# Re-pacing the background work of the expert-choice and gate-building phase: steps per hidden unit, and one idle step fewer per token tile in the three choose generators

A Trainium2 kernel in raw Bass, reviewed for correctness before it was run.

## The reference

~~~python
import jax, jax.numpy as jnp
from jax import lax
import numpy as np
D_MODEL = 1024
BATCH = 1
SEQ = 512
DEPTH = 1
MIX_WIDTH = D_MODEL
RET_HEADS = 4
RET_DK = MIX_WIDTH // (2 * RET_HEADS)
RET_DV = MIX_WIDTH // (2 * RET_HEADS)
RET_WIDTH = RET_HEADS * RET_DV
RET_CHUNK = 128
DIFF_HEADS = 4
DIFF_DQK = MIX_WIDTH // (4 * DIFF_HEADS)
DIFF_DV = 2 * DIFF_DQK
DIFF_WIDTH = DIFF_HEADS * DIFF_DV
Q_BLOCK = 128
IN_SPLITS = [RET_HEADS * RET_DK, RET_HEADS * RET_DK, RET_WIDTH, RET_WIDTH,
             DIFF_HEADS * 2 * DIFF_DQK, DIFF_HEADS * 2 * DIFF_DQK, DIFF_WIDTH]
IN_COLS = sum(IN_SPLITS)
IN_OFFSETS = [int(o) for o in np.cumsum(IN_SPLITS)[:-1]]
PEER_HEADS = 8
PEER_TOPK = 16
N_KEYS = 128
N_EXPERTS = N_KEYS * N_KEYS
PEER_DQ = 256
PEER_TOKEN_BLOCK = 128
RMS_EPS = 1e-6
NEG_INF = -1e30
def rmsnorm(x, g=None):
    xf = x.astype(jnp.float32)
    y = xf * lax.rsqrt(jnp.mean(xf * xf, axis=-1, keepdims=True) + RMS_EPS)
    if g is not None:
        y = y * g.astype(jnp.float32)
    return y.astype(x.dtype)
def lambda_init(layer_idx):
    return 0.8 - 0.6 * float(np.exp(-0.3 * layer_idx))
def retention(q, k, v):
    B, T, H, dk = q.shape
    dv = v.shape[-1]
    C = RET_CHUNK
    N = T // C
    log_gamma = jnp.log1p(-jnp.exp2(-5.0 - jnp.arange(H, dtype=jnp.float32)))
    def chunks(a):
        return a.astype(jnp.float32).reshape(B, N, C, H, a.shape[-1]).transpose(1, 0, 3, 2, 4)
    qc, kc, vc = chunks(q), chunks(k) * (dk ** -0.5), chunks(v)
    idx = jnp.arange(C, dtype=jnp.float32)
    rel = idx[:, None] - idx[None, :]
    intra = jnp.where(rel >= 0, jnp.exp(log_gamma[:, None, None] * jnp.maximum(rel, 0.0)), 0.0)
    cross = jnp.exp(log_gamma[:, None] * (idx + 1.0))
    kdec = jnp.exp(log_gamma[:, None] * (C - 1.0 - idx))
    cdec = jnp.exp(log_gamma * C)
    def step(S, inp):
        qi, ki, vi = inp
        o = jnp.einsum('bhij,bhjv->bhiv', jnp.einsum('bhid,bhjd->bhij', qi, ki) * intra[None], vi)
        o = o + jnp.einsum('bhid,bhdv->bhiv', qi, S) * cross[None, :, :, None]
        S = S * cdec[None, :, None, None] + jnp.einsum('bhjd,bhjv->bhdv', ki * kdec[None, :, :, None], vi)
        return S, o
    S0 = jnp.zeros((B, H, dk, dv), jnp.float32)
    _, o = lax.scan(step, S0, (qc, kc, vc))
    return o.transpose(1, 0, 3, 2, 4).reshape(B, T, H, dv)
def alibi_slopes(n_heads):
    return jnp.exp2(-8.0 * (jnp.arange(n_heads, dtype=jnp.float32) + 1.0) / n_heads)
def diff_attention(q, k, v, lam):
    B, T, H, _, d = q.shape
    dv = v.shape[-1]
    C = Q_BLOCK
    N = T // C
    qb = (q.astype(jnp.float32) * (d ** -0.5)).reshape(B, N, C, H, 2, d).transpose(1, 0, 3, 4, 2, 5)
    kt = k.astype(jnp.float32).transpose(0, 2, 3, 1, 4)
    vt = v.astype(jnp.float32).transpose(0, 2, 1, 3)
    slopes = alibi_slopes(H)
    kpos = jnp.arange(T)
    def block(args):
        qi, start = args
        qpos = start + jnp.arange(C)
        dist = (qpos[:, None] - kpos[None, :]).astype(jnp.float32)
        bias = jnp.where(dist >= 0, -slopes[:, None, None] * dist, NEG_INF)
        s = jnp.einsum('bhpid,bhpjd->bhpij', qi, kt) + bias[None, :, None]
        p = jax.nn.softmax(s, axis=-1)
        a = p[:, :, 0] - lam * p[:, :, 1]
        return jnp.einsum('bhij,bhjv->bhiv', a, vt)
    o = lax.map(block, (qb, jnp.arange(N) * C))
    return o.transpose(1, 0, 3, 2, 4).reshape(B, T, H, dv)
def peer(xn, wq, subkeys, u, v):
    B, T, D = xn.shape
    xt = xn.reshape(-1, PEER_TOKEN_BLOCK, D)
    K = PEER_TOPK
    def block(xb):
        t = xb.shape[0]
        q = (xb @ wq).reshape(t, PEER_HEADS, 2, PEER_DQ // 2)
        s = jnp.einsum('thpd,hpkd->thpk', q, subkeys).astype(jnp.float32)
        s_top, i_top = lax.top_k(s, K)
        cand = (s_top[:, :, 0, :, None] + s_top[:, :, 1, None, :]).reshape(t, PEER_HEADS, K * K)
        c_top, c_idx = lax.top_k(cand, K)
        i1 = jnp.take_along_axis(i_top[:, :, 0], c_idx // K, axis=-1)
        i2 = jnp.take_along_axis(i_top[:, :, 1], c_idx % K, axis=-1)
        e = i1 * N_KEYS + i2
        g = jax.nn.softmax(c_top, axis=-1)
        ue = jnp.take(u, e, axis=0)
        ve = jnp.take(v, e, axis=0)
        act = jax.nn.gelu(jnp.einsum('thkd,td->thk', ue, xb).astype(jnp.float32), approximate=False)
        return jnp.einsum('thk,thkd->td', (g * act).astype(xb.dtype), ve)
    return lax.map(block, xt).reshape(B, T, D)
def first_inputs(seed: int = 0) -> dict:
    key = jax.random.key(seed)
    ks = jax.random.split(key, 13)
    f = jnp.float32
    x = jax.random.normal(ks[0], (BATCH, SEQ, D_MODEL), f)
    norm_mix_g = 1.0 + 0.02 * jax.random.normal(ks[1], (DEPTH, D_MODEL), f)
    w_in = jax.random.normal(ks[2], (DEPTH, D_MODEL, IN_COLS), f) * D_MODEL ** -0.5
    diff_lambda = 0.1 * jax.random.normal(ks[3], (DEPTH, 4, DIFF_DQK), f)
    diff_subln_g = 1.0 + 0.02 * jax.random.normal(ks[4], (DEPTH, DIFF_DV), f)
    w_out = jax.random.normal(ks[5], (DEPTH, MIX_WIDTH, D_MODEL), f) * MIX_WIDTH ** -0.5
    norm_ffn_g = 1.0 + 0.02 * jax.random.normal(ks[6], (DEPTH, D_MODEL), f)
    peer_wq = jax.random.normal(ks[7], (DEPTH, D_MODEL, PEER_HEADS * PEER_DQ), f) * D_MODEL ** -0.5
    peer_subkeys = jax.random.normal(ks[8], (DEPTH, PEER_HEADS, 2, N_KEYS, PEER_DQ // 2), f) * (PEER_DQ // 2) ** -0.5
    peer_u = jax.random.normal(ks[9], (DEPTH, N_EXPERTS, D_MODEL), f) * D_MODEL ** -0.5
    peer_v = jax.random.normal(ks[10], (DEPTH, N_EXPERTS, D_MODEL), f) * PEER_TOPK ** -0.5
    final_norm_g = 1.0 + 0.02 * jax.random.normal(ks[11], (D_MODEL,), f)
    return {"x": x, "norm_mix_g": norm_mix_g, "w_in": w_in, "diff_lambda": diff_lambda,
            "diff_subln_g": diff_subln_g, "w_out": w_out, "norm_ffn_g": norm_ffn_g,
            "peer_wq": peer_wq, "peer_subkeys": peer_subkeys, "peer_u": peer_u,
            "peer_v": peer_v, "final_norm_g": final_norm_g}
def first_block(x, norm_mix_g, w_in, diff_lambda, diff_subln_g, w_out, norm_ffn_g,
              peer_wq, peer_subkeys, peer_u, peer_v, final_norm_g):
    B, T, D = x.shape
    for l in range(DEPTH):
        h = rmsnorm(x, norm_mix_g[l])
        proj = h @ w_in[l]
        rq, rk, rv, rg, dq, dk, dv = jnp.split(proj, IN_OFFSETS, axis=-1)
        ry = retention(rq.reshape(B, T, RET_HEADS, RET_DK), rk.reshape(B, T, RET_HEADS, RET_DK),
                       rv.reshape(B, T, RET_HEADS, RET_DV))
        ry = rmsnorm(ry).reshape(B, T, RET_WIDTH)
        ret_out = (jax.nn.silu(rg.astype(jnp.float32)) * ry).astype(x.dtype)
        li = lambda_init(l)
        lp = diff_lambda[l].astype(jnp.float32)
        lam = jnp.exp(jnp.sum(lp[0] * lp[1])) - jnp.exp(jnp.sum(lp[2] * lp[3])) + li
        dy = diff_attention(dq.reshape(B, T, DIFF_HEADS, 2, DIFF_DQK), dk.reshape(B, T, DIFF_HEADS, 2, DIFF_DQK),
                            dv.reshape(B, T, DIFF_HEADS, DIFF_DV), lam)
        diff_out = (rmsnorm(dy, diff_subln_g[l]) * (1.0 - li)).reshape(B, T, DIFF_WIDTH).astype(x.dtype)
        x = x + jnp.concatenate([ret_out, diff_out], axis=-1) @ w_out[l]
        x = x + peer(rmsnorm(x, norm_ffn_g[l]), peer_wq[l], peer_subkeys[l], peer_u[l], peer_v[l])
    return rmsnorm(x, final_norm_g)
CHUNK = 64
EPS = 1e-6
N_HEADS_A = 8
N_KV_A = 2
HEAD_DIM = 64
ROT_DIM = HEAD_DIM // 4
ROPE_THETA = 500000.0
N_IDX_HEADS = 8
IDX_DIM = 32
IDX_ROT_DIM = IDX_DIM // 4
TOPK_MAX = 256
WIDTH_A = N_HEADS_A * HEAD_DIM
POOL_WINDOWS = (2, 4, 8, 16)
N_POOL_GROUPS = 4
POOL_GROUP_DIM = 128
WIDTH_B = N_POOL_GROUPS * POOL_GROUP_DIM
N_BRANCHES = 2
SPLIT_SIZES = (
    WIDTH_A,
    N_KV_A * HEAD_DIM,
    N_KV_A * HEAD_DIM,
    N_IDX_HEADS * IDX_DIM,
    IDX_DIM,
    N_IDX_HEADS,
    WIDTH_A,
    WIDTH_B,
    WIDTH_B,
    N_BRANCHES * D_MODEL,
)
D_IN = int(sum(SPLIT_SIZES))
SPLIT_POINTS = [int(s) for s in np.cumsum(SPLIT_SIZES)[:-1]]
def rms_norm(t, g):
    tf = t.astype(jnp.float32)
    tf = tf * lax.rsqrt(jnp.mean(tf * tf, axis=-1, keepdims=True) + EPS)
    return (tf * g.astype(jnp.float32)).astype(t.dtype)
def rope_tables(positions, rot_dim):
    half = rot_dim // 2
    inv_freq = ROPE_THETA ** (-jnp.arange(half, dtype=jnp.float32) / half)
    ang = positions.astype(jnp.float32)[..., None] * inv_freq
    return jnp.cos(ang), jnp.sin(ang)
def apply_partial_rope(t, cos, sin):
    half = cos.shape[-1]
    tf = t.astype(jnp.float32)
    c = cos[:, :, None, :]
    s = sin[:, :, None, :]
    t1 = tf[..., :half]
    t2 = tf[..., half:2 * half]
    out = jnp.concatenate([t1 * c - t2 * s, t1 * s + t2 * c, tf[..., 2 * half:]], axis=-1)
    return out.astype(t.dtype)
def dsa_attention(q, k, v, qi, ki, wi, k_sel):
    B, S = q.shape[0], q.shape[1]
    n_blocks = S // Q_BLOCK
    rep = N_HEADS_A // N_KV_A
    key_chunk = jnp.arange(S) // CHUNK
    scale = HEAD_DIM ** -0.5
    def block(i):
        start = i * Q_BLOCK
        qb = lax.dynamic_slice_in_dim(q, start, Q_BLOCK, axis=1)
        qib = lax.dynamic_slice_in_dim(qi, start, Q_BLOCK, axis=1)
        wib = lax.dynamic_slice_in_dim(wi, start, Q_BLOCK, axis=1)
        q_chunk = (start + jnp.arange(Q_BLOCK)) // CHUNK
        allowed = key_chunk[None, :] <= q_chunk[:, None]
        logits = jnp.einsum('bqhd,bsd->bqhs', qib, ki)
        iscore = jnp.einsum('bqhs,bqh->bqs', jax.nn.relu(logits), wib).astype(jnp.float32)
        iscore = jnp.where(allowed[None], iscore, -jnp.inf)
        _, idx = lax.top_k(iscore, k_sel)
        valid = key_chunk[idx] <= q_chunk[None, :, None]
        kg = jax.vmap(lambda kb, ib: kb[ib])(k, idx)
        vg = jax.vmap(lambda vb, ib: vb[ib])(v, idx)
        qg = qb.reshape(B, Q_BLOCK, N_KV_A, rep, HEAD_DIM)
        s = jnp.einsum('bqgrd,bqkgd->bqgrk', qg, kg).astype(jnp.float32) * scale
        s = jnp.where(valid[:, :, None, None, :], s, -jnp.inf)
        p = jax.nn.softmax(s, axis=-1).astype(v.dtype)
        o = jnp.einsum('bqgrk,bqkgd->bqgrd', p, vg)
        return o.reshape(B, Q_BLOCK, N_HEADS_A * HEAD_DIM)
    out = lax.map(block, jnp.arange(n_blocks))
    return out.transpose(1, 0, 2, 3).reshape(B, S, N_HEADS_A * HEAD_DIM)
def multiscale_pool(u, pool_w, pool_scale):
    B, S = u.shape[0], u.shape[1]
    ug = u.astype(jnp.float32).reshape(B, S, N_POOL_GROUPS, POOL_GROUP_DIM)
    cs = jnp.cumsum(ug, axis=1)
    t = jnp.arange(S)
    outs = []
    for g, w in enumerate(POOL_WINDOWS):
        c = cs[:, :, g]
        lagged = jnp.pad(c, ((0, 0), (w, 0), (0, 0)))[:, :S]
        count = jnp.minimum(t + 1, w).astype(jnp.float32)[None, :, None]
        outs.append((c - lagged) / count - ug[:, :, g])
    pooled = jnp.stack(outs, axis=2).astype(u.dtype)
    mixed = jnp.einsum('bsgc,gcd->bsgd', pooled, pool_w)
    return mixed.reshape(B, S, WIDTH_B) * pool_scale
def second_inputs(seed: int = 0) -> dict:
    key = jax.random.key(seed)
    ks = jax.random.split(key, 13)
    f32 = jnp.float32
    x = jax.random.normal(ks[0], (BATCH, SEQ, D_MODEL), f32)
    offsets = jax.random.randint(ks[1], (BATCH, 1), 0, 100000, dtype=jnp.int32)
    positions = (jnp.arange(SEQ, dtype=jnp.int32)[None, :] + offsets).astype(jnp.int32)
    norm_g = 1.0 + 0.02 * jax.random.normal(ks[2], (DEPTH, D_MODEL), f32)
    w_in = jax.random.normal(ks[3], (DEPTH, D_MODEL, D_IN), f32) * D_MODEL ** -0.5
    merge_bias = 0.02 * jax.random.normal(ks[4], (DEPTH, N_BRANCHES, D_MODEL), f32)
    q_norm_g = 1.0 + 0.02 * jax.random.normal(ks[5], (DEPTH, HEAD_DIM), f32)
    k_norm_g = 1.0 + 0.02 * jax.random.normal(ks[6], (DEPTH, HEAD_DIM), f32)
    pool_w = jax.random.normal(ks[7], (DEPTH, N_POOL_GROUPS, POOL_GROUP_DIM, POOL_GROUP_DIM), f32) * POOL_GROUP_DIM ** -0.5
    pool_scale = 1.0 + 0.1 * jax.random.normal(ks[8], (DEPTH, WIDTH_B), f32)
    w_branch_a = jax.random.normal(ks[9], (DEPTH, WIDTH_A, D_MODEL), f32) * WIDTH_A ** -0.5
    w_branch_b = jax.random.normal(ks[10], (DEPTH, WIDTH_B, D_MODEL), f32) * WIDTH_B ** -0.5
    w_out = jax.random.normal(ks[11], (DEPTH, D_MODEL, D_MODEL), f32) * D_MODEL ** -0.5
    return {"x": x, "positions": positions, "norm_g": norm_g, "w_in": w_in,
            "merge_bias": merge_bias, "q_norm_g": q_norm_g, "k_norm_g": k_norm_g,
            "pool_w": pool_w, "pool_scale": pool_scale, "w_branch_a": w_branch_a,
            "w_branch_b": w_branch_b, "w_out": w_out}
def second_block(x, positions, norm_g, w_in, merge_bias, q_norm_g, k_norm_g, pool_w, pool_scale,
              w_branch_a, w_branch_b, w_out):
    B, S = x.shape[0], x.shape[1]
    k_sel = min(TOPK_MAX, S // 4)
    cos_a, sin_a = rope_tables(positions, ROT_DIM)
    cos_i, sin_i = rope_tables(positions, IDX_ROT_DIM)
    for layer in range(DEPTH):
        h = rms_norm(x, norm_g[layer])
        proj = h @ w_in[layer]
        q, k, v, qi, ki, wi, z_a, u_b, z_b, gates = jnp.split(proj, SPLIT_POINTS, axis=-1)
        q = q.reshape(B, S, N_HEADS_A, HEAD_DIM)
        k = k.reshape(B, S, N_KV_A, HEAD_DIM)
        v = v.reshape(B, S, N_KV_A, HEAD_DIM)
        q = apply_partial_rope(rms_norm(q, q_norm_g[layer]), cos_a, sin_a)
        k = apply_partial_rope(rms_norm(k, k_norm_g[layer]), cos_a, sin_a)
        qi = apply_partial_rope(qi.reshape(B, S, N_IDX_HEADS, IDX_DIM), cos_i, sin_i) * (IDX_DIM ** -0.5)
        ki = apply_partial_rope(ki[:, :, None, :], cos_i, sin_i)[:, :, 0, :]
        wi = wi * (N_IDX_HEADS ** -0.5)
        a = dsa_attention(q, k, v, qi, ki, wi, k_sel) * jax.nn.silu(z_a)
        b = multiscale_pool(u_b, pool_w[layer], pool_scale[layer]) * jax.nn.silu(z_b)
        g = jax.nn.sigmoid(gates.reshape(B, S, N_BRANCHES, D_MODEL) + merge_bias[layer])
        y = g[:, :, 0] * (a @ w_branch_a[layer]) + g[:, :, 1] * (b @ w_branch_b[layer])
        x = x + y @ w_out[layer]
    return x
def setup_inputs(seed=0):
    out = dict(first_inputs(seed))
    for name, value in second_inputs(seed + 1).items():
        if name != "x":
            out[name + "_2"] = value
    return out
def reference(
    x, norm_mix_g, w_in, diff_lambda, diff_subln_g, w_out, norm_ffn_g, peer_wq, peer_subkeys,
    peer_u, peer_v, final_norm_g, positions_2, norm_g_2, w_in_2, merge_bias_2, q_norm_g_2,
    k_norm_g_2, pool_w_2, pool_scale_2, w_branch_a_2, w_branch_b_2, w_out_2,
):
    x = first_block(
        x, norm_mix_g, w_in, diff_lambda, diff_subln_g, w_out, norm_ffn_g, peer_wq,
        peer_subkeys, peer_u, peer_v, final_norm_g,
    )
    return second_block(
        x, positions_2, norm_g_2, w_in_2, merge_bias_2, q_norm_g_2, k_norm_g_2, pool_w_2,
        pool_scale_2, w_branch_a_2, w_branch_b_2, w_out_2,
    )
_drawn_inputs = setup_inputs
def setup_inputs(seed=0):
    import zlib
    import numpy as np
    out = dict(_drawn_inputs(seed))
    spreads = {}
    factors = {'diff_lambda': 6.481,
     'diff_subln_g': 3.642,
     'norm_ffn_g': 3.312,
     'norm_g_2': 5.734,
     'merge_bias_2': 8.0,
     'q_norm_g_2': 8.0,
     'k_norm_g_2': 8.0}
    for name, (base, spread) in spreads.items():
        noise = np.random.default_rng([zlib.crc32(name.encode()), seed]).standard_normal(out[name].shape)
        drawn = base * np.exp(spread * noise) if base else spread * noise
        out[name] = __import__('jax').numpy.asarray(drawn.astype(out[name].dtype))
    for name, factor in factors.items():
        out[name] = (out[name] * factor).astype(out[name].dtype)
    return out
~~~

## The kernel before

This version passed the check below.

Parts that the change does not touch are left out, as marked.

~~~python
from concourse import mybir
import concourse.bass as bass
import numpy as np
F32 = mybir.dt.float32
F32R = mybir.dt.float32r
F16 = mybir.dt.float16
I32 = mybir.dt.int32
U32 = mybir.dt.uint32
ALU = mybir.AluOpType
ACT = mybir.ActivationFunctionType
AX_X = mybir.AxisListType.X
P = 128
T = 512
D = 1024
TT = T // P
KT = D // P
BANK = 512
RMS_EPS = 1e-6
NEG = -1e30
RET_HEADS, RET_D = 4, 128
DIFF_HEADS, DIFF_DQK, DIFF_DV = 4, 64, 128
LAMBDA_INIT = 0.8 - 0.6 * float(np.exp(-0.3 * 0))
PEER_HEADS, PEER_TOPK, N_KEYS = 8, 16, 128
HK = PEER_HEADS * PEER_TOPK
HP = PEER_HEADS * 2
A_HEADS, KV_HEADS, HEAD_DIM = 8, 2, 64
IDX_HEADS, IDX_DIM = 8, 32
K_SEL = min(256, T // 4)
ROPE_THETA = 500000.0
POOL_WINDOWS = (2, 4, 8, 16)
class Lane:
# ... lines 32 to 45 left out
    def settle(self, n=None):
        self.wait_ge(self.own, self.steps if n is None else n)
class Region:
    def __init__(self, nc, start):
# ... lines 50 to 55 left out
def semaphores(nc, names):
    return [nc.alloc_semaphore(name) for name in names.split()]
# ... lines 58 to 122 left out
class WeightStream:
    ROWS, RAW, PAIRS = 2, 3, 3
    BYTES = ROWS * BANK * 4 * (RAW + 2 * PAIRS)
# ... lines 126 to 133 left out
    def add(self, name, weights, columns, token_major, n_banks=4, first_row=0):
# ... lines 135 to 138 left out
        for k in range(0, tiles, rows):
            k = (k + first_row) % tiles
            before = self.multiplied_after[-1] if self.chunks else 0
            self.chunks.append((view[:, k:k + rows, :], rows, width))
            self.multiplied_after.append(before + n_banks)
# ... lines 144 to 149 left out
class Machine:
    def __init__(self, nc, dram):
# ... lines 152 to 158 left out
        self.bank = [nc.alloc_psum_tensor(f"bank{i}", [P, BANK], F32) for i in range(8)]
# ... lines 160 to 234 left out
def project_tensor(m, name, data, data_ready, banks, freed, between=None):
# ... lines 236 to 238 left out
    for c in range(g.chunk, g.end):
        weight_high, weight_low = st.part(st.high[c % st.PAIRS], c), st.part(st.low[c % st.PAIRS], c)
        pe.wait_ge(s.weights_low, c + 1)
        for i, b in enumerate(banks):
            if c == g.chunk:
                m.await_bank(b)
            for r in range(g.rows):
                k = (c - g.chunk) * g.rows + r
                if i == 0:
                    pe.wait_ge(*data_ready(k))
                part = slice(i * P, i * P + P if g.token_major else min(i * P + P, g.width))
                if g.token_major:
                    left = (high[:, k, part], low[:, k, part])
                    right = (weight_high[:, r, 0:g.width], weight_low[:, r, 0:g.width])
                    out = m.bank[b][:, 0:g.width]
                else:
                    left = (weight_high[:, r, part], weight_low[:, r, part])
                    right = (high[:, k, :], low[:, k, :])
# ... lines 257 to 286 left out
NORM_X, NORM_DIFF, NORM_RET, NORM_FFN, NORM_LAST, NORM_KV, NORM_Q = (1, 2), 3, 4, (5, 6), (7, 8, 9, 10), 11, 12
# ... lines 288 to 323 left out
DIFF_ITEMS = [(h, t) for h in range(DIFF_HEADS) for t in range(TT)]
EVICTED_ACT = {"diff_q": 0, "diff_k": 4, "diff_v": 8, "ret_q": 10, "ret_k": 12, "ret_v": 14, "ret_gate": 16}
EVICTED_DVE = {"diff_k": 0, "diff_v": 4, "ret_q": 6, "ret_k": 8, "ret_v": 10}
# ... lines 327 to 464 left out
def mixing_scalar(m, keep, b):
# ... lines 466 to 514 left out
    def head_squares(first, h):
        sums = keep.head_scale[:, 4 * first:4 * first + 16]
        for t in range(TT):
# ... lines 518 to 520 left out
            act.engine.activation(b.junk[:, :], head, ACT.Square, accum_out=sums[:, 4 * t + h:4 * t + h + 1]).then_inc(
                s.ret_squared if first else s.diff_squared, 1)
            squared[first] += 1
    def attention():
# ... lines 525 to 558 left out
    for name in ("ret_q", "ret_k", "ret_v"):
        project_scalar(m, name, lambda: next(attending, None))
        for i in (1, 3):
            out = b.token[name] if name == "ret_v" else b.feature[name]
            evict(name, i, out[:, i, :], m.bank[i][:, :])
    def retention():
# ... lines 565 to 602 left out
def mixing_vector(m, keep, b):
# ... lines 604 to 679 left out
        dve.step(v.tensor_scalar(scores[:, 1, 0:n], scores[:, 1, 0:n], share[:, 1:2], None, ALU.mult))
        dve.settle()
        v.scalar_tensor_tensor(out=scores[:, 0, 0:n], in0=scores[:, 0, 0:n], scalar=share[:, 0:1], in1=scores[:, 1, 0:n],
                               op0=ALU.mult, op1=ALU.subtract).then_inc(s.diff_softmaxed, 1)
    def scale_heads(first, nth, factor):
        sums, scratch, scale = (keep.head_scale[:, 32 * n + 4 * first:32 * n + 4 * first + 16] for n in range(3))
        dve.wait_ge(s.ret_squared if first else s.diff_squared, 16)
        dve.step(rms_vector(m, nth, sums, scratch, scale, P))
        dve.settle()
        for t in range(TT):
            for h in range(4):
                head = b.mix[:, t, (first + h) * P:(first + h) * P + P]
                v.scalar_tensor_tensor(out=head, in0=head, scalar=scale[:, 4 * t + h:4 * t + h + 1], in1=factor(h, t),
                                       op0=ALU.mult, op1=ALU.mult).then_inc(s.head_scaled, 1)
            yield
    def attention():
        for i in range(len(DIFF_ITEMS) + 3):
            if i < len(DIFF_ITEMS):
                score(i)
                yield
            if 0 <= i - 3 < len(DIFF_ITEMS) and DIFF_ITEMS[i - 3][1] == TT - 1:
                heads_out.append(i)
            if 0 <= i - 2 < len(DIFF_ITEMS):
                yield
            if 0 <= i - 1 < len(DIFF_ITEMS):
                subtract(i - 1)
                yield
        for _ in range(DIFF_HEADS):
            yield
        yield from scale_heads(0, NORM_DIFF, lambda h, t: b.subln[:, :])
    dve.settle(max(lam_ready, zeroed))
    attending = attention()
    for name in ("ret_q", "ret_k", "ret_v"):
        project_vector(m, name, lambda: next(attending, None))
        for i in (0, 2):
            out = b.token[name] if name == "ret_v" else b.feature[name]
            evict(name, i, out[:, i, :], m.bank[i][:, :])
    def retention():
        dve.wait_ge(s.diff_turned, len(DIFF_ITEMS))
        for h in range(RET_HEADS):
            for j in range(TT):
                n = (TT - j) * P
                dve.wait_ge(s.ret_scored, 4 * h + j + 1)
                if h:
                    dve.wait_ge(s.ret_multiplied, h)
                dve.wait_ge(s.decay_arrived, 16)
                v.tensor_tensor(b.ret_weights[:, j, 0:n], m.bank[4 + j % 2][:, 0:n], keep.decay[:, h * T:h * T + n],
                                ALU.mult).then_inc(s.ret_weighted, 1)
                yield
            yield
    background = attention_then_retention(attending, retention(), heads_out)
    project_vector(m, "ret_gate", lambda: (next(background, None), next(background, None)))
    for _ in background:
        pass
    def split_mix(k, bank):
        dve.wait_ge(s.turned_high, KT + k + 1)
        v.tensor_tensor(b.mix_low[:, k, :], m.bank[bank][:, :], b.mix_high[:, k, :].bitcast(F32), ALU.subtract).then_inc(s.turned_low, 1)
    for k in range(4):
        split_mix(k, 4 + k)
    def retention_rows():
        dve.wait_ge(*evicted(m, "ret_gate", 3))
        yield from scale_heads(4, NORM_RET, lambda h, t: b.token["ret_gate"][:, t, h * P:h * P + P])
        for k in range(4, 8):
            split_mix(k, k)
            yield
    background = retention_rows()
    for g in range(2):
        project_vector(m, f"w_out{g}", lambda: next(background, None))
        for t in range(TT):
            dve.wait_ge(s.multiplied, m.stream.summed(f"w_out{g}", t))
            part = x[:, t, half_of(g)]
            v.tensor_tensor(part, part, m.bank[4 * g + t][:, :], ALU.add).then_inc(s.x_added, 1)
EARLY_BANKS = (0, 1, 2, 3)
GATE_BANKS = (4, 5, 6, 7)
DENSE = TT - 1
TD = DENSE * P
GATE_CHUNK = 64
CHUNKS = TD // GATE_CHUNK
HOT = 16
TWO = 2
BLOCKS = TD // HOT
COMBINE_BANKS = (4, 5, 6, 7, 0, 1)
HALF_TILES = [(half, t) for half in range(2) for t in range(TT)]
ROWS, UNITS = 8, 16
FIRST_ROW = 10
GATE_SCALE = 2.0 ** 15
BATCH = 4
GROUP = 4
PAIR = 2
GROUPS = N_KEYS // GROUP
STEPS = N_KEYS // PAIR
U_RAW, U_PAIRS, OUTS = 4, 3, 3
CHOICE_STEPS = HP // 2 + PEER_HEADS // 2
EARLY = (N_KEYS - 12, N_KEYS - 9, N_KEYS - 7, N_KEYS - 5, N_KEYS - 3, N_KEYS - 2)
def pace(j):
    return 1 + (j % 4 == 3) if j < 64 else 2
def tile_of(i):
    return (i + 1) % TT
def rows_by(n):
    steps = STEPS - 4 - FIRST_ROW
    return min(HK, max(0, (n + 1 - FIRST_ROW) * HK // steps))
class Peer:
    def __init__(self, m, keep):
        nc = m.nc
        region = Region(nc, keep.rows_at)
        self.xn_high = region.tensor("xn_high", [P, KT, T], F32R)
        self.xn_low = region.tensor("xn_low", [P, KT, T], F32R)
        self.chosen = [region.tensor(n, [P, TD], dtype) for n, dtype in (("key1", F16), ("key2", F16), ("gate", F32))]
        region.at = keep.rows_at + 36864
        self.scores_at = region.at
        self.scores = region.tensor("scores", [P, TT, HP, N_KEYS], F32)
        after_scores = region.at
        self.u_raw_at = keep.stream_at - U_RAW * KT * P * 4
        self.subkeys = region.tensor("subkeys", [P, HP, N_KEYS], F32)
        self.query = region.tensor("query", [P, HP, T], F32)
        self.normed = region.tensor("normed_ffn", [P, TT, D], F32)
        assert region.at <= self.u_raw_at
        region = Region(nc, after_scores)
        self.work = [region.tensor(f"top_work{i}", [P, 2 * N_KEYS], F32) for i in range(2)]
        self.cand = [region.tensor(f"candidates{i}", [P, PEER_TOPK, PEER_TOPK], F32) for i in range(2)]
        self.top = region.tensor("top", [P, HP, PEER_TOPK], F32)
        self.places = region.tensor("places", [P, HP, PEER_TOPK], U32)
        self.keys = region.tensor("top_keys", [P, PEER_HEADS, 2, PEER_TOPK], F16)
        self.best = region.tensor("best", [P, PEER_HEADS, PEER_TOPK], F32)
        self.best_at = region.tensor("best_at", [P, PEER_HEADS, PEER_TOPK], U32)
        self.digit = region.tensor("digit", [P, 2, PEER_HEADS, PEER_TOPK], U32)
        self.digit_value = region.tensor("digit_value", [P, 2, PEER_HEADS, PEER_TOPK], F16)
        self.ranks = region.tensor("ranks", [P, PEER_TOPK], F16)
        self.match = region.tensor("match", [P, 2, HK, PEER_TOPK], F16)
        self.picked = region.tensor("picked", [P, 3, HK], F32)
        self.total = region.tensor("gate_total", [P, 2, PEER_HEADS], F32)
        region = Region(nc, self.scores_at)
        self.stages = [region.tensor(f"gate_stage{i}", [P, N_KEYS, GATE_CHUNK], F32) for i in range(2)]
        self.every_key = region.tensor("every_key", [P, N_KEYS, TWO], F16)
        self.parts = [region.tensor(f"gate_part{i}", [P, TD], F16) for i in range(2)]
        rows = [P, HOT // TWO, N_KEYS, TWO]
        self.hot1 = [region.tensor(f"hot1_{i}", rows, F16) for i in range(2)]
        self.hot2 = region.tensor("hot2", rows, F16)
        self.weighed = [[region.tensor(f"hot2_part{p}_{i}", rows, F16) for p in range(2)] for i in range(2)]
        at_raw, at_pairs = Region(nc, self.u_raw_at), Region(nc, keep.stream_at)
        self.u_raw = [at_raw.tensor(f"u_raw{i}", [P, KT, P], F32) for i in range(U_RAW)]
        self.u_high = [at_pairs.tensor(f"u_high{i}", [P, KT, P], F32R) for i in range(U_PAIRS)]
        self.u_low = [at_pairs.tensor(f"u_low{i}", [P, KT, P], F32R) for i in range(U_PAIRS)]
        self.hidden = [at_pairs.tensor(f"hidden{i}", [P, T], F32) for i in range(OUTS)]
        assert at_pairs.at <= keep.stream_at + WeightStream.BYTES
        hot_end = region.at
        region = Region(nc, self.scores_at)
        self.gate_in = [region.tensor(f"gate_in{i}", [P, CHUNKS, GROUP, GATE_CHUNK], F32) for i in range(2)]
        self.hidden_in = [region.tensor(f"hidden_in{i}", [P, GROUP, TD], F32) for i in range(2)]
        self.v_raw = [region.tensor(f"v_raw{i}", [P, PAIR, D], F32) for i in range(2)]
        self.row = [region.tensor(f"row{i}", [P, D], F32) for i in range(2)]
        self.values_at = region.at
        self.v_pair = [[region.tensor(f"v_{n}{i}", [P, PAIR, D], F32R) for n in ("high", "low")] for i in range(2)]
        early = [region.tensor(f"w_{n}0", [P, GROUP, TD], F32R) for n in ("high", "low")]
        self.row.append(region.tensor("row2", [P, D], F32))
        region.at = max(region.at, hot_end)
        self.unit_places = region.tensor("unit_places", [P, HK], U32)
        self.row_places = region.tensor("row_places", [P, HK], U32)
        self.row_gate = region.tensor("row_gate", [P, HK], F32)
        self.unit = region.tensor("row_unit", [P, HK], F32)
        self.row_weight = region.tensor("row_weight", [P, HK], F32)
        self.place_value = region.tensor("place_value", [P, HK], F32)
        self.place_square = region.tensor("place_square", [P, P], F32)
        self.token = region.tensor("token_number", [P, 1], F32)
        assert region.at <= self.u_raw_at
        after_xn = Region(nc, keep.rows_at)
        late = [after_xn.tensor(f"w_{n}1", [P, GROUP, TD], F32R) for n in ("high", "low")]
        self.row.append(after_xn.tensor("row3", [P, D], F32))
        assert after_xn.at <= keep.rows_at + 16384
        self.w_pair = [early, late]
        over_raw = Region(nc, self.u_raw_at)
        self.row += [over_raw.tensor(f"row{i}", [P, D], F32) for i in range(4, ROWS)]
    def rows(self, i):
        return self.cand[i % 2][:, :, :].rearrange("p a b -> p (a b)"), self.work[i % 2][:, :], self.best[:, i, :], self.best_at[:, i, :]
def query_ready(m, i):
    return (m.s.query_act if i % 2 else m.s.query_dve), i // 2 + 1
def scores_ready(m, t, g):
    return (m.s.scores_act if g % 2 else m.s.scores_dve), 2 * t + g // 2 + 1
def scores_sync(m, keep, p):
    sp, s = m.sp, m.s
    sp.wait_ge(s.multiplied, m.stream.summed("w_out1", 3))
    sp.wait_ge(s.x_added, 8)
    sp.wait_ge(s.norm_squared_act, 12)
    sp.engine.dma_start(p.subkeys[:, :, :], m.dram["subkeys"]).then_inc(s.subkeys_arrived, 16)
    for n in range(40, m.open):
        load_weights(m, n)
def scores_tensor(m, keep, p, hidden):
    pe, s = m.pe, m.s
    for k in range(KT):
        m.await_bank(k)
        for t in range(TT):
            pe.wait_ge(s.rows_scaled_act, TT + t + 1)
            pe.wait_ge(s.rows_scaled_dve, TT + t + 1)
            step = pe.engine.transpose(m.bank[k][:, t * P:t * P + P], p.normed[:, t, k * P:k * P + P], keep.ident[:, :])
        step.then_inc(s.turned, 1)
        m.bank_freed[k] = (s.turned_low, 2 * KT + k + 1)
    for g in range(4):
        project_tensor(m, f"wq{g}", (p.xn_high, p.xn_low), lambda k: (s.turned_low, 2 * KT + k + 1),
                       [(g % 2) * 4 + i for i in range(4)], lambda i: query_ready(m, 4 * g + i))
    next(hidden)
    pe.wait_ge(s.subkeys_arrived, 16)
    for t in range(TT):
        for g in range(4):
            b = (4 * t + g) % 8
            m.await_bank(b)
            pe.wait_ge(*query_ready(m, 4 * g + 2))
            pe.wait_ge(*query_ready(m, 4 * g + 3))
            for i in range(4):
                step = pe.engine.matmul(m.bank[b][:, i * P:i * P + P], p.query[:, 4 * g + i, t * P:t * P + P],
                                        p.subkeys[:, 4 * g + i, :], start=True, stop=True)
            step.then_inc(s.keys_scored, 1)
            m.bank_freed[b] = scores_ready(m, t, g)
def scores_scalar(m, keep, p, hidden):
    act, s = m.act, m.s
    halves, total, scratch, scale = small_columns(keep.norm_small)
    act.wait_ge(s.x_added, 8)
    for pair in (0, 2):
        rms_scalar(m, NORM_FFN[pair // 2], scratch[:, pair:pair + 2])
        act.wait_ge(s.norm_scale, 2 + pair // 2 + 1)
        for t in (pair, pair + 1):
            act.engine.activation(p.normed[:, t, half_of(0)], keep.x[:, t, half_of(0)], ACT.Copy,
                                  scale=scale[:, t:t + 1]).then_inc(s.rows_scaled_act, 1)
    for k in range(KT):
        act.wait_ge(s.turned, 2 * KT + k + 1)
        act.engine.activation(p.xn_high[:, k, :], m.bank[k][:, :], ACT.Copy, scale=keep.gains[1][:, k:k + 1]).then_inc(s.turned_high, 1)
    for g in range(4):
        project_scalar(m, f"wq{g}")
        for i in (1, 3):
            act.wait_ge(s.multiplied, m.stream.summed(f"wq{g}", i))
            act.engine.activation(p.query[:, 4 * g + i, :], m.bank[(g % 2) * 4 + i][:, :], ACT.Copy).then_inc(s.query_act, 1)
    next(hidden)
    for t in range(TT):
        for g in (1, 3):
            act.wait_ge(s.keys_scored, 4 * t + g + 1)
            act.engine.activation(p.scores[:, t, 4 * g:4 * g + 4, :], m.bank[(4 * t + g) % 8][:, :].rearrange("p (a k) -> p a k", a=4),
                                  ACT.Copy).then_inc(s.scores_act, 1)
def scores_vector(m, keep, p, hidden):
    dve, s = m.dve, m.s
    v = dve.engine
    halves, total, scratch, scale = small_columns(keep.norm_small)
    for pair in (0, 2):
        two = slice(pair, pair + 2)
        dve.wait_ge(s.norm_squared_act, 8 + pair + 2)
        sums = halves[:, 2 * pair:2 * pair + 4].rearrange("p (t h) -> p t h", h=2)
        dve.step(v.tensor_tensor(total[:, two], sums[:, :, 0], sums[:, :, 1], ALU.add))
        dve.settle()
        rms_vector(m, NORM_FFN[pair // 2], total[:, two], scratch[:, two], scale[:, two], D).then_inc(s.norm_scale, 1)
        dve.wait_ge(s.norm_scale, 2 + pair // 2 + 1)
        for t in (pair, pair + 1):
            v.tensor_scalar(p.normed[:, t, half_of(1)], keep.x[:, t, half_of(1)], scale[:, t:t + 1], None,
                            ALU.mult).then_inc(s.rows_scaled_dve, 1)
    for k in range(KT):
        dve.wait_ge(s.turned_high, 2 * KT + k + 1)
        v.scalar_tensor_tensor(out=p.xn_low[:, k, :], in0=m.bank[k][:, :], scalar=keep.gains[1][:, k:k + 1],
                               in1=p.xn_high[:, k, :].bitcast(F32), op0=ALU.mult, op1=ALU.subtract).then_inc(s.turned_low, 1)
    for g in range(4):
        project_vector(m, f"wq{g}")
        for i in (0, 2):
            dve.wait_ge(s.multiplied, m.stream.summed(f"wq{g}", i))
            v.tensor_copy(p.query[:, 4 * g + i, :], m.bank[(g % 2) * 4 + i][:, :]).then_inc(s.query_dve, 1)
    next(hidden)
    for t in range(TT):
        for g in (0, 2):
            dve.wait_ge(s.keys_scored, 4 * t + g + 1)
            v.tensor_copy(p.scores[:, t, 4 * g:4 * g + 4, :],
                          m.bank[(4 * t + g) % 8][:, :].rearrange("p (a k) -> p a k", a=4)).then_inc(s.scores_dve, 1)
def choose_tensor(m, keep, p):
    pe, s = m.pe, m.s
    yield
    for t in range(TT):
        for _ in range(CHOICE_STEPS + 6):
            yield
        if t < DENSE:
            b = GATE_BANKS[t % 4]
            pe.wait_ge(s.picked, t + 1)
            m.await_bank(b)
            for i in range(3):
                step = pe.engine.transpose(m.bank[b][:, i * P:i * P + P], p.picked[:, i, :], keep.ident[:, :])
            step.then_inc(s.picked_turned, 1)
            m.bank_freed[b] = (s.picked_moved, 3 * t + 3)
        yield
def choose_scalar(m, keep, p):
    act, s = m.act, m.s
    yield
    for t in range(TT):
        for _ in range(CHOICE_STEPS):
            yield
        act.wait_ge(s.gate_shifted, t + 1)
        act.engine.activation(p.picked[:, 2, :], p.picked[:, 2, :], ACT.Exp).then_inc(s.gate_powered, 1)
        for _ in range(6):
            yield
        if t < DENSE:
            b = GATE_BANKS[t % 4]
            act.wait_ge(s.picked_turned, t + 1)
            for i in range(3):
                act.engine.activation(p.chosen[i][:, t * P:t * P + P], m.bank[b][:, i * P:i * P + P], ACT.Copy).then_inc(s.picked_moved, 1)
        yield
def top_sixteen(dve, pairs):
    v = dve.engine
    first = [dve.step(v.max(top[:, 0:8], values)) for values, work, top, places in pairs]
    for n, (values, work, top, places) in enumerate(pairs):
        dve.settle(first[n])
        dve.step(v.max_index(places[:, 0:8], top[:, 0:8], values))
    rest = [dve.step(v.match_replace(work, top[:, 0:8], values, -3e38)) for values, work, top, places in pairs]
    for n, (values, work, top, places) in enumerate(pairs):
        dve.settle(rest[n])
        first[n] = dve.step(v.max(top[:, 8:16], work))
    for n, (values, work, top, places) in enumerate(pairs):
        dve.settle(first[n])
        dve.step(v.max_index(places[:, 8:16], top[:, 8:16], work))
def choose_vector(m, keep, p):
    dve, s = m.dve, m.s
    v = dve.engine
    dve.wait_ge(*scores_ready(m, TT - 1, 2))
    dve.wait_ge(*scores_ready(m, TT - 1, 3))
    yield
    for t in range(TT):
        tile = tile_of(t)
        for hp in range(0, HP, 2):
            top_sixteen(dve, [(p.scores[:, tile, hp + i, :], p.work[i][:, 0:N_KEYS], p.top[:, hp + i, :], p.places[:, hp + i, :])
                              for i in range(2)])
            yield
        dve.settle()
        dve.step(v.tensor_copy(p.keys[:, :, :, :].rearrange("p h a r -> p (h a) r"), p.places[:, :, :]))
        for h in range(0, PEER_HEADS, 2):
            for i in range(2):
                a = p.top[:, 2 * (h + i), :].unsqueeze(2).broadcast_to([P, PEER_TOPK, PEER_TOPK])
                c = p.top[:, 2 * (h + i) + 1, :].unsqueeze(1).broadcast_to([P, PEER_TOPK, PEER_TOPK])
                dve.step(v.tensor_tensor(p.cand[i][:, :, :], a, c, ALU.add))
            dve.settle()
            top_sixteen(dve, [p.rows(h), p.rows(h + 1)])
            yield
        gate = p.picked[:, 2, :].rearrange("p (h k) -> p h k", h=PEER_HEADS)
        wide = [P, PEER_HEADS, PEER_TOPK]
        dve.settle()
        dve.wait_ge(s.picked_turned, t)
        v.tensor_tensor(gate, p.best[:, :, :], p.best[:, :, 0:1].broadcast_to(wide), ALU.subtract).then_inc(s.gate_shifted, 1)
        dve.step(v.tensor_scalar(p.digit[:, 0, :, :], p.best_at[:, :, :], 4, None, ALU.logical_shift_right))
        dve.step(v.tensor_scalar(p.digit[:, 1, :, :], p.best_at[:, :, :], 15, None, ALU.bitwise_and))
        dve.settle()
        dve.step(v.tensor_copy(p.digit_value[:, :, :, :], p.digit[:, :, :, :]))
        dve.wait_ge(s.gate_powered, t + 1)
        dve.step(v.tensor_reduce(p.total[:, 0, :], gate, AX_X, ALU.add))
        dve.settle()
        dve.step(v.reciprocal(p.total[:, 1, :], p.total[:, 0, :]))
        dve.settle()
        dve.step(v.tensor_tensor(gate, gate, p.total[:, 1, :].unsqueeze(2).broadcast_to(wide), ALU.mult))
        yield
        wide = [P, 2 * HK, PEER_TOPK]
        match = p.match[:, :, :, :].rearrange("p a k r -> p (a k) r")
        if t == 0:
            dve.step(v.tensor_copy(p.ranks[:, :], keep.counting[:, 0:PEER_TOPK]))
            dve.settle()
        chosen_rank = p.digit_value[:, :, :, :].rearrange("p a h k -> p (a h k)").unsqueeze(2).broadcast_to(wide)
        dve.step(v.tensor_tensor(match, chosen_rank, p.ranks[:, :].unsqueeze(1).broadcast_to(wide), ALU.is_equal))
        dve.settle()
        yield
        for half in range(2):
            part = p.match[:, half, :, :].rearrange("p (h k) r -> p h k r", h=PEER_HEADS)
            of_rank = p.keys[:, :, half, :].unsqueeze(2).broadcast_to([P, PEER_HEADS, PEER_TOPK, PEER_TOPK])
            dve.step(v.tensor_tensor(part, part, of_rank, ALU.mult))
        dve.settle()
        yield
        n = PEER_TOPK // 2
        while n > 1:
            dve.step(v.tensor_tensor(match[:, :, 0:n], match[:, :, 0:n], match[:, :, n:2 * n], ALU.add))
            dve.settle()
            n //= 2
        yield
        both = p.picked[:, 0:2, :].rearrange("p a k -> p (a k)")
        v.tensor_tensor(both, match[:, :, 0], match[:, :, 1], ALU.add).then_inc(s.picked, 1)
        yield
        yield
        if t == DENSE:
            place_rows(m, keep, p)
        yield
def place_rows(m, keep, p):
    dve, s = m.dve, m.s
    v = dve.engine
    key1, key2, gate = (p.picked[:, i, :] for i in range(3))
    dve.wait_ge(s.picked, TT)
    dve.step(v.tensor_tensor(p.place_square[:, :], keep.ident[:, :], keep.counting[:, :], ALU.mult))
    dve.settle()
    dve.step(v.tensor_reduce(p.token[:, :], p.place_square[:, :], AX_X, ALU.add))
    dve.step(v.tensor_copy(p.row_gate[:, :], gate))
    dve.settle()
    dve.step(v.tensor_scalar(p.unit[:, :], key1, float(T), p.token[:, :], ALU.mult, ALU.add))
    dve.settle()
    dve.step(v.scalar_tensor_tensor(out=p.place_value[:, :], in0=key2, scalar=float(P * T), in1=p.unit[:, :], op0=ALU.mult, op1=ALU.add))
    dve.settle()
    v.tensor_copy(p.unit_places[:, :], p.place_value[:, :]).then_inc(s.places_ready, 1)
    dve.step(v.scalar_tensor_tensor(out=p.row_weight[:, :], in0=key1, scalar=float(N_KEYS), in1=key2, op0=ALU.mult, op1=ALU.add))
    dve.settle()
    v.tensor_copy(p.row_places[:, :], p.row_weight[:, :]).then_inc(s.places_ready, 1)
    dve.wait_ge(s.places_ready, 2)
def gates_tensor(m, keep, p):
    pe, s = m.pe, m.s
    for _ in range((1 + 4 + 3) * BATCH):
        yield
    for n in range(BLOCKS):
        for q in range(HOT // BATCH):
            b = GATE_BANKS[q % 4]
            pe.wait_ge(s.hot_parts, 2 * n + 2)
            m.await_bank(b)
            for i in range(BATCH):
                for part in range(2):
                    t, of_two = divmod(q * BATCH + i, TWO)
                    step = pe.engine.matmul(m.bank[b][:, i * P:i * P + P], p.hot1[n % 2][:, t, :, of_two],
                                            p.weighed[n % 2][part][:, t, :, of_two], start=(part == 0), stop=(part == 1))
                if i == BATCH - 1:
                    step.then_inc(s.gates_built, 1)
                    m.bank_freed[b] = (s.gates_moved, 4 * n + q + 1)
                yield
def gates_scalar(m, keep, p):
    act, s = m.act, m.s
    act.wait_ge(s.picked_turned, DENSE)
    act.wait_ge(s.places_ready, 2)
    for _ in range(1 + 4 + 3):
        yield
    for n in range(BLOCKS):
        for q in range(HOT // BATCH):
            at = n * HOT + q * BATCH
            chunk, within = at // GATE_CHUNK, at % GATE_CHUNK
            act.wait_ge(s.gates_built, 4 * n + q + 1)
            if chunk >= 2:
                act.wait_ge(s.gates_stored[chunk % 2], 16 * (chunk // 2))
            act.engine.activation(p.stages[chunk % 2][:, :, within:within + BATCH],
                                  m.bank[GATE_BANKS[q % 4]][:, :].rearrange("p (t k) -> p k t", t=BATCH), ACT.Copy,
                                  scale=1.0 / GATE_SCALE).then_inc(s.gates_moved, 1)
            if within == GATE_CHUNK - BATCH:
                act.wait_ge(s.gates_moved, 4 * n + q + 1)
                act.engine.dma_start(m.dram["gates"][chunk], p.stages[chunk % 2][:, :, :]).then_inc(s.gates_stored[chunk % 2], 16)
            yield
def gates_vector(m, keep, p):
    dve, s = m.dve, m.s
    v = dve.engine
    key1, key2, gate = p.chosen
    shape = [P, HOT // TWO, N_KEYS, TWO]
    every = p.every_key[:, :, :].unsqueeze(1).broadcast_to(shape)
    dve.wait_ge(s.picked_moved, 3 * DENSE)
    dve.step(v.tensor_copy(p.every_key[:, :, :], keep.counting[:, :].unsqueeze(2).broadcast_to([P, N_KEYS, TWO])))
    dve.step(v.tensor_scalar(p.parts[0][:, :], gate[:, :], GATE_SCALE, None, ALU.mult))
    dve.settle()
    dve.step(v.scalar_tensor_tensor(out=p.parts[1][:, :], in0=gate[:, :], scalar=GATE_SCALE, in1=p.parts[0][:, :],
                                    op0=ALU.mult, op1=ALU.subtract))
    dve.settle()
    yield
    def by_token(row, n):
        return row[:, n * HOT:(n + 1) * HOT].rearrange("p (t a) -> p t a", a=TWO).unsqueeze(2).broadcast_to(shape)
    def make_hot(n):
        if n >= 2:
            dve.wait_ge(s.gates_built, 4 * (n - 1))
        dve.step(v.tensor_tensor(p.hot1[n % 2][:, :, :, :], every, by_token(key1, n), ALU.is_equal))
        yield
        dve.wait_ge(s.hot_parts, 2 * n)
        dve.step(v.tensor_tensor(p.hot2[:, :, :, :], every, by_token(key2, n), ALU.is_equal))
        dve.settle()
        yield
        for half in range(2):
            v.tensor_tensor(p.weighed[n % 2][half][:, :, :, :], p.hot2[:, :, :, :], by_token(p.parts[half], n),
                            ALU.mult).then_inc(s.hot_parts, 1)
            yield
    yield from make_hot(0)
    for _ in range(3):
        yield
    for n in range(BLOCKS):
        following = make_hot(n + 1) if n + 1 < BLOCKS else iter(())
        for q in range(HOT // BATCH):
            next(following, None)
# ... lines 1149 to 1425 left out
def outputs_added(m, half, t):
    return (m.s.v_added, DENSE * half + t) if t else (m.s.rows_added, HK)
TWO_PI = 2.0 * float(np.pi)
TURN = (6.28125, float(np.float32(1.9350051879882812e-03)), 0.0)
TURN = (TURN[0], TURN[1], TWO_PI - TURN[0] - TURN[1])
ROUND = 1.5 * 2.0 ** 23
PI_BELOW = 3.1415925
FREQS = 12
SPARE = 1.2
MADE = {"kvi": 0, "u_b": 4, "z_b": 8, "z_a": 12, "q": 16}
MOVED = (2, 4, 5, 6, 10, 11, 12, 13, 14)
TURN_KEYS, TURN_INDEX_Q, TURN_INDEX_K, TURN_Q = 0, 2, 4, 5
A_ITEMS = [(t, h) for t in range(TT) for h in range(A_HEADS)]
COLUMNS = IDX_DIM + IDX_HEADS
ROUNDS = K_SEL // 8
# ... lines 1441 to 1586 left out
def two_tensor(m, keep, w, combining):
# ... lines 1588 to 1709 left out
    for half in range(2):
        for branch in range(2):
            if half == 0:
                freed = lambda i: (s.gate_moved, 4 * branch + i + 1)
            else:
                freed = lambda i: (s.gate_opened, 8 + 4 * branch + i + 1)
            project_tensor(m, f"gate{half}{branch}", h, h_ready, range(4), freed, between(spare, mixes, attending, choosing, attending))
# ... lines 1717 to 1737 left out
def two_scalar(m, keep, w, combining):
# ... lines 1739 to 1894 left out
    for half in range(2):
        for branch in range(2):
            name = f"gate{half}{branch}"
            project_scalar(m, name, between(spare, mixes, attending, choosing, attending))
            for i in range(4):
                act.wait_ge(s.multiplied, m.stream.summed(name, i))
                if half == 0:
                    act.engine.activation(w.gate[branch][:, i, :], m.bank[i][:, :], ACT.Copy).then_inc(s.gate_moved, 1)
                else:
                    act.wait_ge(s.y_low, 4)
                    open_gate(branch, i, half, m.bank[i][:, :])
# ... lines 1906 to 1933 left out
def two_vector(m, keep, w, combining):
# ... lines 1935 to 2061 left out
    def scoring():
        for t in range(1, TT):
            n = (t + 1) * P
            total = w.bias[:, t, 0:n]
            for head in range(IDX_HEADS):
# ... lines 2067 to 2071 left out
                v.scalar_tensor_tensor(out=total, in0=w.relus[head % 2][:, 0:n], scalar=w.weight[:, t, head:head + 1],
                                       in1=total if head else w.allowed[:, T - n:T], op0=ALU.mult, op1=ALU.add).then_inc(s.index_added, 1)
                yield index_cost(t)
    chosen = [0]
# ... lines 2076 to 2277 left out
OUTPUT = "out"
def program(nc, dram):
    dram["gates"] = nc.dram_tensor("gates_scratch", [T // GATE_CHUNK, P, N_KEYS, GATE_CHUNK], F32).ap()
    dram["hidden"] = nc.dram_tensor("hidden_scratch", [N_KEYS, P, T], F32).ap()
# ... lines 2282 to 2294 left out
def kernel(**inputs):
# ... lines 2296 to 2330 left out
    for name, array in laid.items():
        array = _np.ascontiguousarray(array)
        arrays[f"in_{name}"] = array
        dram[name] = nc.dram_tensor(f"in_{name}", array.shape, _mybir.dt.from_np(array.dtype), kind="ExternalInput").ap()
    dram[OUTPUT] = nc.dram_tensor("result", (T, D), F32, kind="ExternalOutput").ap()
# ... lines 2336 to 2339 left out
~~~

## The change

While the hidden-unit projections run, the top-k choice and then the gate matrices are built by generators on the tensor, scalar and vector engines, advanced `pace(j)` steps per hidden unit. The change removes one idle step per token tile from all three choose generators, so a tile takes 18 steps instead of 19. It also raises the early pace to three steps per two units until unit 52, then two per unit. The choice and the gates should finish earlier, leaving more slack before the early part of the combine phase.

~~~diff
--- before.py
+++ after.py
@@ -771,9 +771,9 @@
 U_RAW, U_PAIRS, OUTS = 4, 3, 3
 CHOICE_STEPS = HP // 2 + PEER_HEADS // 2
 EARLY = (N_KEYS - 12, N_KEYS - 9, N_KEYS - 7, N_KEYS - 5, N_KEYS - 3, N_KEYS - 2)
 def pace(j):
-    return 1 + (j % 4 == 3) if j < 64 else 2
+    return 1 + j % 2 if j < 52 else 2
 def tile_of(i):
     return (i + 1) % TT
 def rows_by(n):
     steps = STEPS - 4 - FIRST_ROW
@@ -946,9 +946,9 @@
 def choose_tensor(m, keep, p):
     pe, s = m.pe, m.s
     yield
     for t in range(TT):
-        for _ in range(CHOICE_STEPS + 6):
+        for _ in range(CHOICE_STEPS + 5):
             yield
         if t < DENSE:
             b = GATE_BANKS[t % 4]
             pe.wait_ge(s.picked, t + 1)
@@ -965,9 +965,9 @@
         for _ in range(CHOICE_STEPS):
             yield
         act.wait_ge(s.gate_shifted, t + 1)
         act.engine.activation(p.picked[:, 2, :], p.picked[:, 2, :], ACT.Exp).then_inc(s.gate_powered, 1)
-        for _ in range(6):
+        for _ in range(5):
             yield
         if t < DENSE:
             b = GATE_BANKS[t % 4]
             act.wait_ge(s.picked_turned, t + 1)
@@ -1047,9 +1047,8 @@
             n //= 2
         yield
         both = p.picked[:, 0:2, :].rearrange("p a k -> p (a k)")
         v.tensor_tensor(both, match[:, :, 0], match[:, :, 1], ALU.add).then_inc(s.picked, 1)
-        yield
         yield
         if t == DENSE:
             place_rows(m, keep, p)
         yield
~~~

## The check

The check is the build for the chip, then a run in the instruction-level simulator with its race detector on. The run must end, and the outputs must be finite and agree with the reference within bounds. The ways it can end:

A. it passes
B. a data race: two accesses to the same memory (SBUF, PSUM or DRAM) that nothing orders, a PSUM bank conflict among them
C. a semaphore race: a wait that different increments can meet, or an increment or clear that is not ordered with a wait and can change what the wait sees
D. deadlock or hang: instructions wait on each other for ever, whether the build finds the cycle, the simulator stops, or the run times out
E. NaN or inf turns up in an output or on the way
F. wrong values: finite, but they differ from the reference by more than the check allows
G. a read of memory that was never written or still holds another tile's data, or an access out of bounds
H. the build refuses the kernel: no space, an operand or instruction that the hardware rules do not allow, or a check of the builder such as low-precision accumulation
I. the chip stops the program with an error

## The review, before the run

**Lockstep of the three generators.** This is the first risk, because the engines are matched only by the number of yields.
- `choose_vector`, per tile: 8 yields for `hp`, 4 for `h`, one after the gate, one after the match, one after the halves, one after the tree, then two. That is 18.
- `choose_tensor`: `CHOICE_STEPS + 5` = 17, plus the final yield, gives 18.
- `choose_scalar`: 12 + 5 + 1 = 18.
- With the leading yield, each has 73 (before: 77). All three therefore enter the gates phase at the same step.

**Order inside a tile (offsets 0 to 17).**
- DVE and ACT exchange `gate_shifted` and `gate_powered` at offset 12, as before.
- DVE increments `picked` at 16. PE transposes at 17 behind `pe.wait_ge(s.picked, t + 1)`, and ACT moves at 17 behind `picked_turned`.
- The gap from `picked` to the transpose falls from two steps to one, so a pace of two could put both in one unit.
- If the first step falls in unit 0, even units run step 3m and odd units run 3m+1 and 3m+2. `picked` lands on steps 17, 35, 53 (units 11, 23, 35). The transposes land on 18, 36, 54 (units 12, 24, 36). PE always waits on an earlier unit.

**Deadlock in the gates phase.** DVE finishes block 1 at gates step 11 and PE needs it at step 12. DVE's `gates_built` wait at step 12 needs PE's step 11.
- Before: steps 88 and 89, both in unit 68, since 80 steps precede unit 64.
- After: steps 84 and 85, both in unit 55, since 78 precede unit 52.
- The pairing is identical, and the old version passed with it.

**Reuse of `p.picked`.** DVE rewrites the gate row only after `dve.wait_ge(s.picked_turned, t)`. The key rows are rewritten later in the same tile. Exp waits for `gate_shifted`. No removed yield stood in for one of these waits.

**`place_rows`, now one step earlier.** It starts with `dve.wait_ge(s.picked, TT)`, and its later reads are separated by `settle()`. The Vector engine page of the Trainium skill says that consecutive DVE instructions do not make a read-after-write safe. That matters here because doubled steps run back to back. The newly adjacent offsets (0,1), (3,4), (6,7), (9,10), (12,13), (15,16) either settle before the dependent read or repeat pairs that the old pace already ran together.

**Overlays.** The stages cover 65,536 bytes from `scores_at`, over scores and choice scratch (about 51.8 KB). The first stage write follows `act.wait_ge(s.places_ready, 2)` and `picked_turned >= DENSE`, so earlier scheduling cannot overtake the readers. The hot tiles begin above the scratch, and `gates_vector` waits for `picked_moved >= 9`.

**PSUM.** Transposes use banks 4, 5 and 6 behind `await_bank`, and release on `3 * t + 3`, which matches three ACT copies. Gate banks are released by `gates_moved`. Neither count changes.

**DMA semaphores.** `gates_stored[chunk % 2]` has one store in flight per stage, because `16 * (chunk // 2)` is awaited before the stage is reused.

**Budget.** Choice plus gates need 73 + 104 = 177 steps, against 78 + 152 = 230 available. They end near unit 101 (before: near 114). `EARLY` begins at 116, so the slack grows.

**Numerics and shapes.** No operand, dtype or arithmetic changes, and `1 + j % 2` parses as intended.

**Least trusted place.** The hidden-unit loop that calls `pace` is not shown. If it primes the generators by one step, `picked` and the transpose fall in the same unit. That can hang if DVE's foreground work for unit j waits on PE work of unit j that sits after the transpose. A hard-coded unit 64 there would be another danger. The visible lines support neither.

Chances: A 85%, B 4%, C 1%, D 6%, E 0.5%, F 2%, G 0.5%, H 0.5%, I 0.5%.

Forecast: A

## The result

The version passed the check. It also gave the right result on a Trainium2 chip.

## An earlier try

An earlier version of this change deadlocked:

~~~text
DeadlockException: Deadlock detected!
simulate(): machine quiescent with 7 timeline(s) still parked — deadlock:
  core 0 I-12464: parked on SemWait { wait: SyncWait { sync_type: semaphore, id: 156, ant_name: Some("gate_shifted"), wait_mode: sem_ge_imm, wait_value: Some(3), wait_reg: None }, receive_overhead_ns: 8 }
  core 0 I-12466: parked on DeviceAcquire { device: Engine { engine: Activation, component: WAIT_STAGE }, role: OTHER, parts: DeviceParts { mask: 65535, mode: 0 } }
  core 0 I-15416: parked on SemWait { wait: SyncWait { sync_type: semaphore, id: 170, ant_name: Some("u_high"), wait_mode: sem_ge_imm, wait_value: Some(37), wait_reg: None }, receive_overhead_ns: 7 }
  core 0 I-15418: parked on DeviceAcquire { device: Engine { engine: DVE, component: WAIT_STAGE }, role: OTHER, parts: DeviceParts { mask: 65535, mode: 0 } }
  core 0 I-17751: parked on SemWait { wait: SyncWait { sync_type: semaphore, id: 190, ant_name: Some("places_ready"), wait_mode: sem_ge_imm, wait_value: Some(2), wait_reg: None }, receive_overhead_ns: 8 }
[cut]
~~~

From that version to this one:

~~~diff
--- before.py
+++ after.py
@@ -1042,19 +1042,18 @@
         yield
         n = PEER_TOPK // 2
         while n > 1:
             dve.step(v.tensor_tensor(match[:, :, 0:n], match[:, :, 0:n], match[:, :, n:2 * n], ALU.add))
             dve.settle()
             n //= 2
         yield
         both = p.picked[:, 0:2, :].rearrange("p a k -> p (a k)")
         v.tensor_tensor(both, match[:, :, 0], match[:, :, 1], ALU.add).then_inc(s.picked, 1)
-        yield
         yield
         if t == DENSE:
             place_rows(m, keep, p)
         yield
 def place_rows(m, keep, p):
     dve, s = m.dve, m.s
     v = dve.engine
     key1, key2, gate = (p.picked[:, i, :] for i in range(3))
     dve.wait_ge(s.picked, TT)
~~~

## Which parts matter

Each of these was run through the same check:

- the change without its part at lines 775 to 775 (from `return 1 + (j % 4 == 3) if j < 64 else 2`) of the kernel before: passed the check
- the change without its part at lines 950 to 950 (from `for _ in range(CHOICE_STEPS + 6):`) of the kernel before: passed the check
- the change without its part at lines 969 to 969 (from `for _ in range(6):`) of the kernel before: passed the check

## Why

The change holds because `choose_vector` lost a step per tile when `choose_scalar` did, so ACT's wait on DVE stays in the step of DVE's increment instead of moving ahead of it. The earlier try decides this. It differs from the passing version by a single `yield` after the `picked` increment in `choose_vector`, and it deadlocked.

**Steps per tile.** After the change each generator takes 18 steps: 8 + 4 + 6 in `choose_vector`, 12 + 5 + 1 in `choose_scalar`, 17 + 1 in `choose_tensor`. In the earlier try the vector side still took 19. With one leading yield, and counting steps from 0:
- ACT's `act.wait_ge(s.gate_shifted, t + 1)` falls in step 13 + 18t: 13, 31, 49.
- DVE's increment of `gate_shifted` fell in step 13 + 19t: 13, 32, 51. It is now 13, 31, 49.

If step 0 falls in unit 0, the new pace puts step 3m in unit 2m and steps 3m+1 and 3m+2 in unit 2m+1. In the earlier try, tile 1 then had steps 31 and 32, both in unit 21. Tile 2 had ACT's step 49 in unit 33 and DVE's step 51 in unit 34. The message agrees: `gate_shifted` is parked at `wait_value: Some(3)`, which is t = 2.

**The cycle, in code order.**
- The waiter on `gate_shifted` is ACT, because `choose_scalar` holds the wait shown. DVE increments that semaphore later in its own stream.
- The wait on `u_high` for 37 is most likely DVE's, because a DVE timeline is parked just behind it. If so, it stands before DVE's third `gate_shifted` increment, which had not come.
- If ACT raises `u_high`, as the name suggests, its 37th increment stands behind the parked exponential wait, and the cycle closes. The loop that raises `u_high` is left out, so this last edge is inferred.

With equal counts ACT's wait and DVE's increment share a step, the arrangement of the version before.

**The skews that were tolerated.** Each of the other two yield changes could be left out alone and the check still passed.
- With the `CHOICE_STEPS + 6` line kept, PE transposes at steps 19, 38, 57, while ACT waits for `picked_turned` at 18, 36, 54. It passed.
- With `range(6)` kept, ACT's exponential falls at steps 13, 32, 51, 70, while DVE waits for `gate_powered` at 13, 31, 49, 67. It passed.

A late ACT is therefore harmless at this size, and so is an ACT that comes early to its wait on PE, while an ACT that came early to its wait on DVE hung. This fits a foreground in which DVE follows ACT, but the visible lines do not prove it.

**The new pace.** With the old pace and 18 steps everywhere the check also passed. The new pace passed with matched counts, and the first gate blocks keep their order through `hot_parts`, `gates_built` and `gates_moved`.

**Memory reuse.** Earlier steps could have met unfinished readers. DVE rewrites the gate row only after `dve.wait_ge(s.picked_turned, t)`. The stages overwrite the scores only after `act.wait_ge(s.places_ready, 2)`. The transposes' banks pass through `m.await_bank(b)` and a release at `3 * t + 3`. None of these counts changed, and the race detector reported nothing.

**Not settled.** Whether the old pace would have saved the 19-step vector generator is not run. Whether PE's `picked` wait would also have hung is not settled, because DVE, as read above, stopped before its third increment of `picked`, and the message is cut. No timing is shown, so any gain in speed is open.

## On a chip

This version also gave the right result on a Trainium2 chip, as the result states, so the simulator and the chip agree for the inputs tried. In the lines shown, the order rests on semaphore waits rather than on timing, and the change adds no new PSUM sharing; whether the new pacing is faster on the chip rests on nothing shown.

## The review in hindsight

The forecast was right, and the deciding step came first: "the engines are matched only by the number of yields", followed by the count of 18 for each generator. The earlier try, with 19 on the vector side, shows that this was the live risk and that D was the proper alternative.

One point could have gone further. The least-trusted paragraph and the unit arithmetic follow `picked` and PE's transpose. The shown deadlock is on the other handshake, `gate_shifted` between DVE and ACT, which the review closed with "as before". Equal counts do justify that phrase, but the review did not work out what a difference of one step would do there. Steps 49 and 51 at t = 2 would have shown the skew from the printed code; whether it hangs depends on the hidden-unit loop, which is left out.

The review also did not ask which generators must match. The runs with one part left out show that a PE or ACT generator one step longer per tile still passes.

## What to carry to other kernels

When work is interleaved by generators on several engines, count the yields per trip on every engine after any edit, and multiply the difference by the trip number: here a skew of one step per tile was harmless at tile 1 and fatal at tile 2. Check the direction of the skew too: an ACT that came early to a wait on DVE hung, while an ACT or PE that came late passed here, even though DVE or ACT then came early to a wait on it. A pass in one direction, or for one pair of engines, settles nothing about another. In-order engines turn an early wait into a block on all work behind it, so place each wait against the foreground work that its producer still needs.
